# A change to a kernel

A Trainium2 kernel in raw Bass. Each change is traced through the code before it is run; then its result is given, and at the end why.

## The inputs

From the reference program:

~~~python
D_MODEL = 2048
BATCH = 1
SEQ = 1024
DEPTH = 1
DEC_BATCH = 1
DEC_SEQ = 32
PAST_LEN = 512
CHUNK = 64
HEAD_DIM = 64
MIX_WIDTH = D_MODEL
N_HEADS_TOTAL = MIX_WIDTH // HEAD_DIM
H_A = 3 * N_HEADS_TOTAL // 8
H_B = 3 * N_HEADS_TOTAL // 8
H_B_KV = H_B // 3
H_C = N_HEADS_TOTAL - H_A - H_B
W_A = H_A * HEAD_DIM
W_B = H_B * HEAD_DIM
KV_B = H_B_KV * HEAD_DIM
W_C = H_C * HEAD_DIM
SB_BLOCK = 128
WINDOW = 128
B_PREV_CHUNKS = WINDOW // CHUNK
C_PREV_CHUNKS = 8
C_REACH = C_PREV_CHUNKS * CHUNK
REL_CLIP = 128
NORM_EPS = 1e-6
MASK_VALUE = -1e30
SPLIT_SIZES = (W_A, W_A, W_A, W_A, W_B, KV_B, KV_B, W_B, W_C, W_C, W_C, W_C)
D_IN = sum(SPLIT_SIZES)
kernel_name = 'hybrid_streaming_sb_swa_chunkband_step'
_drawn_inputs = setup_inputs
def setup_inputs(seed: int = 0) -> dict:
    key = jax.random.key(seed)
    ks = jax.random.split(key, 14)
    lb, lc = min(WINDOW, PAST_LEN), min(C_REACH, PAST_LEN)
    f32 = jnp.float32
    return {
        'x_prompt': jax.random.normal(ks[0], (BATCH, SEQ, D_MODEL), f32),
        'x_sample': jax.random.normal(ks[1], (DEC_BATCH, DEC_SEQ, D_MODEL), f32),
        'cache_a_k': jax.random.normal(ks[2], (DEPTH, DEC_BATCH, PAST_LEN, H_A, HEAD_DIM), f32),
        'cache_a_v': jax.random.normal(ks[3], (DEPTH, DEC_BATCH, PAST_LEN, H_A, HEAD_DIM), f32),
        'cache_b_k': jax.random.normal(ks[4], (DEPTH, DEC_BATCH, lb, H_B_KV, HEAD_DIM), f32),
        'cache_b_v': jax.random.normal(ks[5], (DEPTH, DEC_BATCH, lb, H_B_KV, HEAD_DIM), f32),
        'cache_c_k': jax.random.normal(ks[6], (DEPTH, DEC_BATCH, lc, H_C, HEAD_DIM), f32),
        'cache_c_v': jax.random.normal(ks[7], (DEPTH, DEC_BATCH, lc, H_C, HEAD_DIM), f32),
        'norm_pre': 1.0 + 0.1 * jax.random.normal(ks[8], (DEPTH, D_MODEL), f32),
        'norm_post': 1.0 + 0.1 * jax.random.normal(ks[9], (DEPTH, D_MODEL), f32),
        'w_in': jax.random.normal(ks[10], (DEPTH, D_MODEL, D_IN), f32) * D_MODEL ** -0.5,
        'w_out': jax.random.normal(ks[11], (DEPTH, MIX_WIDTH, D_MODEL), f32) * MIX_WIDTH ** -0.5,
        'attn_sinks': 0.5 * jax.random.normal(ks[12], (DEPTH, H_B), f32),
        'rel_bias': 0.1 * jax.random.normal(ks[13], (DEPTH, H_C, 2 * REL_CLIP + 1), f32),
    }
def setup_inputs(seed=0):
    import zlib
    import numpy as np
    out = dict(_drawn_inputs(seed))
    spreads = {}
    factors = {'attn_sinks': 6.947, 'rel_bias': 7.318}
    for name, (base, spread) in spreads.items():
        noise = np.random.default_rng([zlib.crc32(name.encode()), seed]).standard_normal(out[name].shape)
        drawn = base * np.exp(spread * noise) if base else spread * noise
        out[name] = jnp.asarray(drawn.astype(out[name].dtype))
    for name, factor in factors.items():
        out[name] = (out[name] * factor).astype(out[name].dtype)
    return out
~~~

## The kernel

This version passes the check below. Parts that the changes do not touch are left out, as marked.

~~~python
from contextlib import ExitStack
import concourse.bass as bass
import numpy as np
from concourse import mybir
F32, F32R, BF16 = mybir.dt.float32, mybir.dt.float32r, mybir.dt.bfloat16
ALU, ACT, AX = mybir.AluOpType, mybir.ActivationFunctionType, mybir.AxisListType
P = 128
D = 2048
KT = D // P
SEQ, DEC, PAST = 1024, 32, 512
TOK = SEQ + DEC
GROUPS = 3
GN = TOK // GROUPS
DH = 64
CHUNK = 64
H_A, H_B, H_BKV, H_C = 12, 12, 4, 8
W_A, W_B, KV_B, W_C = H_A * DH, H_B * DH, H_BKV * DH, H_C * DH
NA, NB, NC = H_A // 2, H_BKV // 2, H_C // 2
REP = H_B // H_BKV
WINDOW, CLIP = 128, 128
EPS = 1e-6
# ... lines 22 to 24 left out
A_Q, A_K, A_V, A_G = 0, W_A, 2 * W_A, 3 * W_A
# ... lines 26 to 29 left out
PIECE = 512
RING = 4
TILES = 4 * NA + (2 + 2 * REP) * NB + 4 * NC
PAIRS = NA + REP * NB + NC
TT = SEQ // P
TR = 7
GATE_PARTS = 8
BQ = 4 * P
# ... lines 38 to 51 left out
def build(nc, x_prompt, x_sample, cache_a_k, cache_a_v, cache_b_k, cache_b_v, cache_c_k, cache_c_v,
          norm_pre, norm_post, w_in, w_out, attn_sinks, rel_bias, alibi,
          y_prompt, y_sample, ak_p, av_p, ak_s, av_s, bk_p, bv_p, bk_s, bv_s, ck_p, cv_p, ck_s, cv_s):
    ctx = ExitStack()
    with ctx:
        def sb(name, shape, dt=F32):
            return ctx.enter_context(nc.sbuf_tensor(name, shape, dt))
        def sem(name):
            return ctx.enter_context(nc.semaphore(name))
        act_hi_t = sb("act_hi", [P, KT * TOK + P - DEC], F32R)
        act_lo_t = sb("act_lo", [P, KT * TOK + P - DEC], F32R)
        act_hi = act_hi_t[:, 0:KT * TOK].rearrange("p (k t) -> p k t", k=KT)
        act_lo = act_lo_t[:, 0:KT * TOK].rearrange("p (k t) -> p k t", k=KT)
        w_raw = sb("w_raw", [P, RING, PIECE])
        w_hi = sb("w_hi", [P, RING, PIECE], F32R)
        w_lo = sb("w_lo", [P, RING, PIECE], F32R)
        arena = sb("arena", [P, 11616])
        at = [0]
        def cut(n):
            at[0] += n
            return arena[:, at[0] - n:at[0]]
        kT = cut(TOK + P - DEC)
        qT, gT, oT = cut(TOK), cut(TOK), cut(TOK)
        v_nat = cut(9 * P).rearrange("p (b c) -> p b c", b=9)
        kc = cut(4 * P).rearrange("p (b c) -> p b c", b=4)
        vc = cut(4 * P).rearrange("p (b c) -> p b c", b=4)
        kcT = cut(4 * P)
        work0 = at[0]
        work = cut(4608)
        k_nat = work[:, 0:9 * P].rearrange("p (b c) -> p b c", b=9)
        e_buf = [work[:, 512 * i:512 * i + 512] for i in (0, 1)]
        sp_buf = [work[:, 512 * i:512 * i + 512] for i in (2, 3)]
        r_buf = [work[:, 512 * i:512 * i + 512] for i in (4, 5)]
        wt_buf = [work[:, 512 * i:512 * i + 512] for i in (6, 7)]
# ... lines 86 to 93 stand in the diff
                 [w_raw[:, 2 * i:2 * i + 2, :].rearrange("p a b -> p (a b)") for i in (0, 1)]]
        mask_c = sb("mask_c", [P, 640])
        ident = sb("ident", [P, P])
        neg_tri = sb("neg_tri", [P, P])
        neg_ones = sb("neg_ones", [P, P])
        ident_b = sb("ident_b", [P, P], BF16)
        mask_b = sb("mask_b", [P, P], BF16)
        small = sb("small", [P, 170])
        ssq, var = small[:, 0:9], small[:, 9:18]
# ... lines 103 to 112 stand in the diff
        X = 3
        O_BANK = 7
# ... lines 115 to 121 stand in the diff
        consts = sem("consts")
        rel_in, ext_made, ext_out, toep_out = sem("rel_in"), sem("ext_made"), sem("ext_out"), sem("toep_out")
        raw_in = [sem(f"raw_in{i}") for i in range(RING)]
        hi_made, lo_made, piece_used = sem("hi_made"), sem("lo_made"), sem("piece_used")
        proj_done, proj_out = sem("proj_done"), sem("proj_out")
        tr_done, tr_out = sem("tr_done"), sem("tr_out")
        kc_in, vc_in = sem("kc_in"), sem("vc_in")
        k_stored, v_stored, cache_moved = sem("k_stored"), sem("v_stored"), sem("cache_moved")
        z_ready, e_ready, e_capped, l_ready = sem("z_ready"), sem("e_ready"), sem("e_capped"), sem("l_ready")
        sp_ready, r_ready, t_done, w_ready, pv_done = (sem(n) for n in ("sp_ready", "r_ready", "t_done", "w_ready", "pv_done"))
        gate_exp, gate_made = sem("gate_exp"), sem("gate_made")
        o_done, mix_made, mix_stored = sem("o_done"), sem("mix_made"), sem("mix_stored")
        bias_in, bias_made = sem("bias_in"), sem("bias_made")
        s_ready, s_biased, p_exp, den_made, p_normed = (sem(n) for n in ("s_ready", "s_biased", "p_exp", "den_made", "p_normed"))
        pt_done, pt_out, bpv_done = sem("pt_done"), sem("pt_out"), sem("bpv_done")
        mixed_in = [sem(f"mixed_in{i}") for i in range(4)]
        mx_hi, mx_lo = sem("mx_hi"), sem("mx_lo")
        post_in = [sem("post_in0"), sem("post_in1")]
        y_done, y_sq, y_out = sem("y_done"), sem("y_sq"), sem("y_out")
        yv_sum, yv_var, yv_std, yv_rstd = (sem(n) for n in ("yv_sum", "yv_var", "yv_std", "yv_rstd"))
        res_in = [sem("res_in0"), sem("res_in1")]
        fin_made, y_stored = sem("fin_made"), sem("y_stored")
        w_in_v = w_in[0].rearrange("(k p) c -> p k c", p=P)
        w_out_v = w_out[0].rearrange("(k p) c -> p k c", p=P)
        CONSTS = 9
        passed = {e.engine: sem(f"passed_{n}") for n, e in (("pe", nc.tensor), ("dve", nc.vector), ("pool", nc.gpsimd))}
        def a_tile(i, n):
            return 4 * i + n
        def b_tile(b, n):
            return 4 * NA + (2 + 2 * REP) * b + n
        def c_tile(c, n):
            return 4 * NA + (2 + 2 * REP) * NB + 4 * c + n
        def stored(kind, i, r=0):
            if kind == "a":
                return 16 * i + 1
            if kind == "b":
                return 16 * NA + 32 * (REP * i + r) + 1
# ... lines 159 to 167 left out
        TOKSETS = ((0, 1, 2, 3), (4, 5, 6, 7, 8))
# ... lines 169 to 178 left out
        def _(sp):
            def cols(T, base, halves=None):
                for q in range(4):
                    if not (isinstance(T, int) and T == 0):
                        sp.wait_ge(lo_made, 4 * T + q - 3)
                    dst = w_raw[:, q, :].rearrange("p (k c) -> p k c", k=4)
                    if halves is None:
                        sp.dma_start(dst, w_in_v[:, 4 * q:4 * q + 4, bass.ds(base, P)]).then_inc(raw_in[q], 16)
                    else:
                        for s, b in enumerate(halves):
                            sp.dma_start(dst[:, :, 64 * s:64 * s + 64],
                                         w_in_v[:, 4 * q:4 * q + 4, bass.ds(b, 64)]).then_inc(raw_in[q], 8 * 2)
            def caches(kind, i):
                _, pair, kv = numbers(kind, i)
                if not isinstance(i, int) or kind != "a" or i > 0:
# ... lines 194 to 196 left out
                for cache, dst, s in ((ck, kc, kc_in), (cv, vc, vc_in)):
                    src = cache[0, 0].rearrange("(b p) h d -> p b (h d)", p=P)
                    sp.dma_start(dst[:, 0:nb, :], src[:, :, bass.ds(P * i, P)]).then_inc(s, 16)
            def store(kind, i, which):
# ... lines 201 to 203 left out
                src, s = ((k_nat, k_stored), (v_nat, v_stored))[which]
# ... lines 205 to 207 left out
                sp.dma_start(prompt[0, 0].rearrange("(b p) h d -> p b (h d)", p=P)[:, :, bass.ds(P * i, P)],
                             src[:, (SEQ - keep) // P:8, :]).then_inc(s, 16)
                sp.dma_start(sample[0, 0].rearrange("t h d -> t (h d)")[total - DEC:total, bass.ds(P * i, P)],
                             src[0:DEC, 8, :]).then_inc(s, 16)
            def store_mixed(pair, rows):
                sp.wait_ge(mix_made, 3 * pair + 4)
                n = P // len(rows)
                for s, row in enumerate(rows):
                    sp.dma_start(mixed_d[bass.ds(row, n), :], oT[n * s:n * s + n, :]).then_inc(mix_stored, 16)
            def unit_a(i, nxt):
                caches("a", i)
                cols(a_tile(i, 1), A_V + P * i)
                cols(a_tile(i, 2), A_Q + P * i)
                cols(a_tile(i, 3), A_G + P * i)
                store("a", i, 0)
# ... lines 223 to 238 stand in the diff
            sp.dma_start(toep_d, bass.AP(ext_d, P - 1, [[384, H_C], [-1, P], [1, 2 * P]])).then_inc(toep_out, 16)
            sp.wait_ge(x_lo, 4 * (TT + 1))
            unit_a(0, lambda: cols(a_tile(1, 0), A_K + P))
            with sp.Fori(1, NA - 1) as i:
                unit_a(i, lambda: cols(a_tile(i + 1, 0), A_K + P * i + P))
            unit_a(NA - 1, lambda: cols(b_tile(0, 0), B_K))
            for b in range(NB):
                caches("b", b)
                cols(b_tile(b, 1), B_V + P * b)
                for r in range(REP):
                    h0 = 2 * REP * b + r
                    pair = NA + REP * b + r
                    cols(b_tile(b, 2 + 2 * r), None, [B_Q + DH * h0, B_Q + DH * (h0 + REP)])
                    if r == 1:
                        store("b", b, 1)
                    if r:
                        store_mixed(pair - 1, [W_A + DH * (h0 - 1), W_A + DH * (h0 - 1 + REP)])
                    sp.wait_ge(o_done, 3 * pair)
                    for s in (0, 1):
                        sp.dma_start(bias[:, s, 0:2 * P], alibi[h0 + REP * s]).then_inc(bias_in, 16)
                        sp.dma_start(sink_in[:, s:s + 1],
                                     attn_sinks[0, h0 + REP * s:h0 + REP * s + 1].partition_broadcast(P)).then_inc(bias_in, 16)
                    cols(b_tile(b, 3 + 2 * r), None, [B_G + DH * h0, B_G + DH * (h0 + REP)])
                    if r == 0:
                        store("b", b, 0)
                if b + 1 < NB:
                    cols(b_tile(b + 1, 0), B_K + P * (b + 1))
                else:
                    cols(c_tile(0, 0), C_K)
                store_mixed(pair, [W_A + DH * h0, W_A + DH * (h0 + REP)])
            def unit_c(c, nxt):
                caches("c", c)
                cols(c_tile(c, 1), C_V + P * c)
                cols(c_tile(c, 2), C_Q + P * c)
                for s in (0, 1):
                    sp.dma_start(bias[:, s, 3 * P:5 * P], toep_d[bass.ds(2 * c + s, 1)].rearrange("o q k -> (o q) k")).then_inc(bias_in, 16)
                cols(c_tile(c, 3), C_G + P * c)
                store("c", c, 0)
                if nxt:
                    cols(c_tile(c + 1, 0), C_K + P * c + P)
                else:
                    for k in range(RING):
                        out_piece(0, 0, k)
                store("c", c, 1)
                if not nxt:
                    sp.wait_ge(proj_done, 3 * TILES)
                    sp.wait_ge(mix_stored, MIX_ALL - 16)
                    for j in range(4):
                        mixed_load(4 * j, min(4 * j + 4, KT - 1), mixed_in[j])
                store_mixed(NA + REP * NB + c, [W_A + W_B + P * c])
            def out_piece(g, n, k):
                pc = P3 + KT * NCH * g + KT * n + k
                sp.wait_ge(lo_made, pc - 3)
                sp.dma_start(w_raw[:, k % RING, :], w_out_v[:, k, bass.ds(PIECE * n, PIECE)]).then_inc(raw_in[k % RING], 16)
# ... lines 293 to 301 left out
            def gain_chunk(g, n):
                if not (g == 0 and n < 2):
                    sp.wait_ge(y_out, out_count(NCH * g + n - 1))
                sp.dma_start(post_gain[n % 2], norm_post[0, PIECE * n:PIECE * n + PIECE].partition_broadcast(P)).then_inc(post_in[n % 2], 16)
            def residual(g, e):
# ... lines 307 to 310 left out
                if tt < TT:
                    sp.dma_start(x_res[g][half], x_prompt[0, P * tt:P * tt + P, c]).then_inc(res_in[half], 16)
                else:
                    sp.dma_start(x_res[g][half][0:DEC, :], x_sample[0, :, c]).then_inc(res_in[half], 16)
            halves = 2 * len(TOKSETS[0])
            for g in range(2):
                for n in range(NCH):
                    gain_chunk(g, n)
                    for k in range(RING, KT):
# ... lines 320 to 325 left out
                    elif g == 0:
                        for k in range(RING):
                            out_piece(1, 0, k)
                        residual(0, 0)
                        residual(0, 1)
            sp.wait_ge(lo_made, P3 + 2 * KT * NCH)
            for e in range(halves, 2 * (TT + 1)):
                residual(1, e)
        @block.tensor
        def _(pe):
            mm = nc.tensor.matmul
            def wait_for(s, value, apart):
                if apart:
# ... lines 339 to 385 stand in the diff
                    if lot == 4:
                        pe.wait_ge(tr_out, TR * kvn + g + 1)
                    if g < 2:
                        for n in range(4):
                            t = 4 * g + n
                            last = nc.tensor.transpose(bank(b, P, P, P * n), src[:, P * t:P * t + P], ident[:, :])
                    else:
                        last = nc.tensor.transpose(bank(b, P, DEC), src[:, SEQ:TOK], ident[:, :])
                    last.then_inc(tr_done, 1)
            def turn_cache(kvn, nb):
                pe.wait_ge(kc_in, 16 * (kvn + 1))
                for n in range(nb):
                    last = nc.tensor.transpose(bank(X + 3, P, P, P * n), kc[:, n, :], ident[:, :])
                last.then_inc(tr_done, 1)
            def stick_breaking(i, T, pair, kvn):
                pe.wait_ge(proj_out, 3 * (T + 2) + 6)
                pe.wait_ge(tr_out, TR * kvn + TR)
                base = NSTEP_A * i
                def scores(t):
                    zb = X + t % 4
                    if t >= 4:
                        pe.wait_ge(w_ready, base + t - 3)
                    if t < len(A_STEPS):
                        j, h, kt, c0, _ = A_STEPS[t]
                        hp = slice(DH * h, DH * h + DH)
                        last = mm(bank(zb, BQ - c0, P, c0), kT[hp, P * kt:P * kt + P], qT[hp, BQ * j + c0:BQ * j + BQ],
                                  start=True, stop=False, skip_group_check=True)
                        if kt >= 4 * j:
                            last = mm(bank(zb, P, P, c0), ident_b[:, :], mask_b[:, :], start=False, stop=False,
                                      skip_group_check=True)
                    else:
                        h = t - len(A_STEPS)
                        hp = slice(DH * h, DH * h + DH)
                        for blk in range(5):
                            keys = kcT[hp, P * blk:P * blk + P] if blk < 4 else kT[hp, SEQ:SEQ + P]
                            mm(bank(zb, DEC, P, DEC * blk), keys, qT[hp, SEQ:TOK], start=(blk == 0), stop=False,
                               skip_group_check=True)
                        last = mm(bank(zb, DEC, P, DEC * 4), ident_b[:, :], mask_b[:, 0:DEC],
                                  start=False, stop=False, skip_group_check=True)
                    last.then_inc(z_ready, 1)
                def suffix(t):
# ... lines 427 to 429 left out
                    if t < len(A_STEPS):
                        j, h, kt, c0, pos = A_STEPS[t]
                        last = mm(bank(zb, BQ - c0, P, c0), neg_tri[:, :], sp_t[:, c0:BQ], start=False, stop=(pos == 0),
                                  skip_group_check=True)
                        if pos:
                            pe.wait_ge(r_ready, R_BEFORE[-1] * i + R_BEFORE[t])
                            c1 = A_STEPS[t - 1][3]
                            last = mm(bank(zb, BQ - c1, P, c1), neg_ones[:, :], r_buf[pos % 2][:, c1:BQ],
                                      start=False, stop=True, skip_group_check=True)
                    else:
                        mm(bank(zb, 5 * DEC), neg_tri[:, :], sp_t[:, 0:5 * DEC], start=False, stop=False,
                           skip_group_check=True)
                        for blk in range(1, 5):
                            later = sp_t[:, DEC * blk:DEC * blk + DEC].unsqueeze(1).broadcast_to([P, blk, DEC])
                            last = mm(bank(zb, DEC * blk), neg_ones[:, :], later, start=False, stop=(blk == 4),
                                      skip_group_check=True)
                    last.then_inc(t_done, 1)
                def values(t):
# ... lines 448 to 451 left out
                    if t < len(A_STEPS):
                        j, h, kt, c0, pos = A_STEPS[t]
                        hp = slice(DH * h, DH * h + DH)
                        last = mm(ps[hp, 512 * O_BANK + c0:512 * O_BANK + BQ], v_nat[:, kt, hp], wt[:, c0:BQ],
                                  start=(pos == 0), stop=(kt == 0), skip_group_check=True)
                    else:
                        h = t - len(A_STEPS)
                        hp = slice(DH * h, DH * h + DH)
                        for blk in range(5):
                            rows = P if blk < 4 else DEC
                            v = vc[:, blk, hp] if blk < 4 else v_nat[0:DEC, 8, hp]
                            last = mm(ps[hp, 512 * O_BANK:512 * O_BANK + DEC], v, wt[0:rows, DEC * blk:DEC * blk + DEC],
                                      start=(blk == 0), stop=(blk == 4), skip_group_check=True)
                    last.then_inc(o_done if t in ENDS_A else pv_done, 1)
                pe.wait_ge(vc_in, 16 * (kvn + 1))
                pe.wait_ge(proj_out, 3 * (T + 3) + 6)
# ... lines 468 to 474 left out
            def band(n, nb, T, pair, kvn):
                pe.wait_ge(proj_out, 3 * T + 6)
                pe.wait_ge(tr_out, TR * kvn + TR)
                pe.wait_ge(vc_in, 16 * (kvn + 1))
                pe.wait_ge(proj_out, 3 * T + 9)
# ... lines 480 to 483 left out
                def scores(t):
# ... lines 485 to 489 left out
                    if m < TT:
                        nk = keys_of(m)
                        k0 = P * (m + 1) - nk
                        for c in range(0, nk, 512):
                            w = min(512, nk - c)
                            last = mm(bank(sb_, w, P, c), qT[hp, P * m:P * m + P], kT[hp, k0 + c:k0 + c + w],
                                      start=True, stop=True, skip_group_check=True)
                    else:
                        mm(bank(sb_, nc_keys, DEC), qT[hp, SEQ:TOK], kcT[hp, 0:nc_keys], start=True, stop=True,
                           skip_group_check=True)
                        last = mm(bank(sb_, DEC, DEC, nc_keys), qT[hp, SEQ:TOK], kT[hp, SEQ:TOK],
                                  start=(nc_keys == 512), stop=True, skip_group_check=True)
                    last.then_inc(s_ready, 1)
                def turn_p(t):
# ... lines 504 to 508 left out
                    if m < TT:
                        for c in range(keys_of(m) // P):
                            last = nc.tensor.transpose(bank(0, P, P, P * c), s[:, P * c:P * c + P], ident[:, :])
                    else:
                        for c in range(nc_keys // P):
                            nc.tensor.transpose(bank(0, DEC, P, DEC * c), s[0:DEC, P * c:P * c + P], ident[0:DEC, 0:DEC])
                        c = nc_keys // P
                        last = nc.tensor.transpose(bank(0, DEC, DEC, DEC * c), s[0:DEC, nc_keys:nc_keys + DEC],
                                                   ident[0:DEC, 0:DEC])
                    last.then_inc(pt_done, 1)
                def values(t):
# ... lines 520 to 525 left out
                    if m < TT:
                        nk = keys_of(m) // P
                        out = ps[hp, 512 * O_BANK + P * (m % 4):512 * O_BANK + P * (m % 4) + P]
                        for c in range(nk):
                            last = mm(out, v_nat[:, m + 1 - nk + c, hp], pT[:, P * c:P * c + P],
                                      start=(c == 0), stop=(c == nk - 1), skip_group_check=True)
                    else:
                        out = ps[hp, 512 * O_BANK:512 * O_BANK + DEC]
                        for c in range(nc_keys // P):
                            mm(out, vc[:, c, hp], pT[:, DEC * c:DEC * c + DEC], start=(c == 0), stop=False,
                               skip_group_check=True)
                        c = nc_keys // P
                        last = mm(out, v_nat[0:DEC, 8, hp], pT[0:DEC, DEC * c:DEC * c + DEC], start=False, stop=True,
                                  skip_group_check=True)
                    last.then_inc(o_done if t in ENDS_B else bpv_done, 1)
                pe.wait_ge(proj_out, 3 * T + 9)
                for t in range(NSTEP_B + 3):
                    if t < NSTEP_B:
                        scores(t)
                    if 0 <= t - 2 < NSTEP_B:
                        turn_p(t - 2)
                    if 0 <= t - 3:
                        values(t - 3)
            def key_values(kind, T, kvn):
                project(T)
                project(T + 1)
                pe.wait_ge(proj_out, 3 * T + 6)
                turn_rows(kT, kvn, 0)
                turn_cache(kvn, 1 if kind == "b" else 4)
                project(T + 2)
                pe.wait_ge(proj_out, 3 * (T + 1) + 6)
                turn_rows(oT, kvn, 4)
                project(T + 3)
            with pe.Fori(0, NA) as i:
                T, pair, kvn = numbers("a", i)
                key_values("a", T, kvn)
                stick_breaking(i, T, pair, kvn)
            with pe.Fori(0, NB) as b:
                T, pair, kvn = numbers("b", b)
                key_values("b", T, kvn)
                for r in range(REP):
                    if r:
                        project(T + 2 + 2 * r)
                        project(T + 3 + 2 * r)
                    band(REP * b + r, 2, T + 2 + 2 * r, pair + r, kvn)
            with pe.Fori(0, NC) as c:
                T, pair, kvn = numbers("c", c)
                key_values("c", T, kvn)
                band(REP * NB + c, 5, T + 2, pair, kvn)
            pe.wait_ge(mix_made, 3 * PAIRS + 1)
            def out_chunk(g, n, first, last_chunk=False):
                toks = TOKSETS[g]
                ends = LAST_PIECES if last_chunk else END_PIECES
                by_piece = [(k, j) for k in range(KT - ends) for j in range(len(toks))]
                by_tile = [(k, j) for j in range(len(toks)) for k in range(KT - ends, KT)]
                for k, j in by_piece + by_tile:
                    if j == 0:
                        if first:
                            pe.wait_ge(mx_lo, k + 1)
                        pe.wait_ge(lo_made, P3 + KT * (NCH * g + n) + k + 1)
                    if k == 0 and not first:
                        before = (0, NCH * len(TOKSETS[0]))[g] + len(toks) * n + j - len(toks) + 1
                        if g == 1 and isinstance(n, int) and n == 0:
                            before = min(j + 1, len(TOKSETS[0])) + (NCH - 1) * len(TOKSETS[0])
                        pe.wait_ge(y_out, before)
                    th = act_hi_t[:, TOK * k + P * toks[j]:TOK * k + P * toks[j] + P]
                    tl = act_lo_t[:, TOK * k + P * toks[j]:TOK * k + P * toks[j] + P]
                    mm(bank(j), th, w_hi[:, k % RING, :], start=(k == 0), stop=False)
                    mm(bank(j), th, w_lo[:, k % RING, :], start=False, stop=False)
                    last = mm(bank(j), tl, w_hi[:, k % RING, :], start=False, stop=(k == KT - 1))
                    if k == KT - 1:
                        last.then_inc(y_done, 1)
                    elif j == len(toks) - 1:
                        last.then_inc(piece_used, 1)
            out_chunk(0, 0, True)
            with pe.Fori(1, NCH) as n:
                out_chunk(0, n, False)
            out_chunk(1, 0, False)
            with pe.Fori(1, NCH - 1) as n:
                out_chunk(1, n, False)
            out_chunk(1, NCH - 1, False, True)
# ... lines 607 to 638 stand in the diff
                    if q < 3:
                        act.wait_ge(piece_used, 3 * T + q + 1)
                    else:
                        act.wait_ge(proj_done, 3 * T + 3)
                    fn(w_hi[:, q, :], w_raw[:, q, :], ACT.Copy).then_inc(hi_made, 1)
            def rows_out(dst, kvn, lot):
                for g in range(3):
                    act.wait_ge(tr_done, TR * kvn + lot + g + 1)
                    if g < 2:
                        fn(dst[:, 4 * g:4 * g + 4, :], bank(X + g).rearrange("p (b c) -> p b c", b=4),
                           ACT.Copy).then_inc(tr_out, 1)
                    else:
                        fn(dst[0:DEC, 8, :], bank(X + g, P, DEC), ACT.Copy).then_inc(tr_out, 1)
            def keys_out(kind, kvn):
# ... lines 653 to 655 left out
                act.wait_ge(tr_done, TR * kvn + 4)
                fn(kcT[:, 0:P * nb], bank(X + 3, P * nb), ACT.Copy).then_inc(tr_out, 1)
# ... lines 658 to 660 left out
            def gate(T, pair, kvn, st):
                act.wait_ge(proj_out, 3 * T + 6)
                act.wait_ge(tr_done, TR * kvn + TR)
                act.wait_ge(mix_stored, st)
                fn(oT[:, :], gT[:, :], ACT.Exp, scale=-1.0).then_inc(gate_exp, 1)
# ... lines 666 to 670 left out
            def stick_breaking(i, pair, kvn):
# ... lines 672 to 675 left out
                for t in range(NSTEP_A + 2):
                    if t < NSTEP_A:
# ... lines 678 to 681 left out
                        fn(e_buf[t % 2][:, a:b], bank(X + t % 4, b - a, P, a), ACT.Exp).then_inc(e_ready, 1)
                    u = t - 1
                    if 0 <= u < NSTEP_A:
                        a, b = span(u)
                        act.wait_ge(e_capped, base + u + 1)
                        fn(e_buf[u % 2][:, a:b], e_buf[u % 2][:, a:b], ACT.Ln, bias=1.0).then_inc(l_ready, 1)
                    u = t - 2
                    if u >= 0:
# ... lines 690 to 693 left out
                        fn(wt_buf[u % 2][:, a:b], bank(X + u % 4, b - a, P, a), ACT.Exp).then_inc(w_ready, 1)
            def band(n, nb, pair):
                base = NSTEP_B * n
                ncb = 1 if nb == 2 else 4
                for t in range(NSTEP_B + 2):
                    if t < NSTEP_B:
# ... lines 700 to 704 left out
                        fn(s, s, ACT.Exp, bias=neg_max[0:rows, t:t + 1], scale=-1.0,
                           accum_out=row_sum[0:rows, t:t + 1]).then_inc(p_exp, 1)
                    u = t - 2
                    if u >= 0:
# ... lines 709 to 712 left out
                        if m < TT:
                            nk = P * min(m + 1, nb)
                            fn(pT_buf[u % 2][:, 0:nk], bank(0, nk), ACT.Copy).then_inc(pt_out, 1)
                        else:
                            c = DEC * ncb
                            fn(pT_buf[u % 2][:, 0:c], bank(0, c), ACT.Copy)
                            fn(pT_buf[u % 2][0:DEC, c:c + DEC], bank(0, DEC, DEC, c), ACT.Copy).then_inc(pt_out, 1)
# ... lines 720 to 763 left out
            def mixed_hi(k):
                act.wait_ge(mixed_in[k // 4], 16 if k < KT - 1 else 32)
                fn(act_hi[:, k, :], act_lo[:, k, :].bitcast(F32), ACT.Copy).then_inc(mx_hi, 1)
            for k in range(4):
                mixed_hi(k)
            def std_of(tt):
                rows = P if tt < TT else DEC
                act.wait_ge(yv_var, tt + 1)
                fn(std_y[0:rows, tt:tt + 1], var_y[0:rows, tt:tt + 1], ACT.Sqrt).then_inc(yv_std, 1)
            def squares(g, n, j):
                rows = P if TOKSETS[g][j] < TT else DEC
                act.wait_ge(y_done, out_count(NCH * g + n) + j + 1)
                fn(y[0:rows, j, PIECE * n:PIECE * n + PIECE], bank(j, 512, rows), ACT.Square,
                   accum_out=ssq_y[0:rows, 4 * TOKSETS[g][j] + n:4 * TOKSETS[g][j] + n + 1]).then_inc(y_sq, 1)
            def next_hi(g, n, k):
                act.wait_ge(raw_in[k % RING], R3 + 16 * (4 * (NCH * g + n) + k // 4) + 32)
                if k < KT - 1:
                    act.wait_ge(piece_used, 3 * TILES + (KT - 1) * (NCH * g + n) + k + 1)
                else:
                    act.wait_ge(y_done, out_count(NCH * g + n + 1))
                fn(w_hi[:, k % RING, :], w_raw[:, k % RING, :], ACT.Copy).then_inc(hi_made, 1)
            for g in (0, 1):
                for n in range(NCH):
# ... lines 787 to 806 left out
                    for k in range(KT - END_PIECES, KT):
# ... lines 808 to 810 left out
        def _(dve):
            v = nc.vector
            for g in range(GROUPS):
                v.memset(small[:, 150 + g:151 + g], 0.0).then_inc(proj_out, 1)
            v.memset(small[:, 155:156], 0.0).then_inc(mix_made, 1)
            v.memset(kT[:, TOK:TOK + P - DEC], 0.0)
            v.memset(act_hi_t[:, KT * TOK:].bitcast(F32), 0.0)
            v.memset(act_lo_t[:, KT * TOK:].bitcast(F32), 0.0)
            dve.wait_ge(rel_in, 16)
            v.tensor_copy(ext[:, 0:P], tab[:, 2 * CLIP:2 * CLIP + 1].broadcast_to([H_C, P])).then_inc(ext_made, 1)
            v.tensor_copy(ext[:, P:P + 2 * CLIP], tab[:, 2 * CLIP - 1::-1]).then_inc(ext_made, 1)
            dve.wait_ge(gain_in, 16)
            def refined_rstd(r, var_, s, n):
                t = newton[0:r.shape[0], :]
                v.reciprocal(r, r).then_inc(s, 1)
                dve.wait_ge(s, 4 * n + 1)
                v.scalar_tensor_tensor(t, r, var_, r, ALU.mult, ALU.mult).then_inc(s, 1)
                dve.wait_ge(s, 4 * n + 2)
                v.tensor_scalar(t, t, -0.5, 1.5, ALU.mult, ALU.add).then_inc(s, 1)
# ... lines 830 to 866 stand in the diff
                        for g in range(GROUPS):
                            dve.wait_ge(proj_done, 3 * T + g + 1)
                            d = dst[:, GN * g:GN * g + GN]
                            if scale is None:
                                v.tensor_copy(d, bank(g, GN)).then_inc(proj_out, 1)
                            else:
                                v.tensor_scalar(d, bank(g, GN), scale, None, ALU.mult).then_inc(proj_out, 1)
                    low(4 * T + 4 + q, q)
            def make_gate(pair, c):
                part = slice(TOK // GATE_PARTS * c, TOK // GATE_PARTS * (c + 1))
                made = 3 * GATE_PARTS * pair + 3 * c
                dve.wait_ge(gate_exp, pair + 1)
                v.tensor_scalar(oT[:, part], oT[:, part], 1.0, None, ALU.add).then_inc(gate_made, 1)
                dve.wait_ge(gate_made, made + 1)
                v.reciprocal(oT[:, part], oT[:, part]).then_inc(gate_made, 1)
                dve.wait_ge(gate_made, made + 2)
                v.tensor_tensor(gT[:, part], gT[:, part], oT[:, part], ALU.mult).then_inc(gate_made, 1)
            def mix(pair, n):
# ... lines 885 to 887 left out
                v.tensor_tensor(oT[:, a:b], bank(O_BANK, b - a), gT[:, a:b], ALU.mult).then_inc(mix_made, 1)
# ... lines 889 to 912 left out
            def band(n, nb, pair):
                base = NSTEP_B * n
                ncb = 1 if nb == 2 else 4
                for t in range(NSTEP_B + 1):
                    if t == 11:
                        mix(pair, 0)
                    if t < NSTEP_B:
# ... lines 920 to 930 left out
                        v.tensor_tensor_reduce(out=s_buf[t % 3][0:rows, 0:nk], in0=bank(X + 2 * (t % 2), nk, rows),
                                               in1=bias[0:rows, h, a:a + nk], scale=-1.0,
                                               scalar=neg_sink[0:rows, h:h + 1] if nb == 2 else -NEG,
                                               op0=ALU.add, op1=ALU.min, accum_out=neg_max[0:rows, t:t + 1]).then_inc(s_biased, 1)
# ... lines 935 to 937 left out
                    if u >= 0:
# ... lines 939 to 946 left out
                        v.tensor_scalar(s, s, r, None, ALU.mult).then_inc(p_normed, 1)
# ... lines 948 to 957 left out
            with dve.Fori(0, NB) as b:
# ... lines 959 to 962 left out
                for r in range(REP):
                    tile(T + 2 + 2 * r, qT, SCALE)
                    tile(T + 3 + 2 * r, gT)
                    dve.wait_ge(bias_in, 64 * (REP * b + r + 1))
                    v.tensor_scalar(neg_sink[:, :], sink_in[:, :], -1.0, None, ALU.mult).then_inc(bias_made, 1)
# ... lines 968 to 970 left out
            with dve.Fori(0, NC) as c:
# ... lines 972 to 977 left out
                dve.wait_ge(bias_in, 64 * REP * NB + 32 * c + 32)
                for h in (0, 1):
                    v.tensor_scalar(bias[:, h, 0:3 * P], mask_c[:, 0:3 * P], bias[:, h, 3 * P:3 * P + 1], None, ALU.add)
                    last = v.tensor_tensor(bias[:, h, 4 * P:5 * P], bias[:, h, 4 * P:5 * P], mask_c[:, 4 * P:5 * P], ALU.add)
                last.then_inc(bias_made, 1)
# ... lines 983 to 992 left out
            def with_gain(g, n, j):
# ... lines 994 to 996 left out
                v.tensor_tensor(y[0:rows, j, PIECE * n:PIECE * n + PIECE], bank(j, 512, rows),
                                post_gain[n % 2][0:rows, :], ALU.mult).then_inc(y_out, 1)
# ... lines 999 to 1134 left out
~~~

## The check

Each version is built for the chip and then run in the instruction-level simulator with its race detector on. The run must end, and the outputs must be finite and agree with the reference within bounds. A version can fail by a data race, a semaphore race, a deadlock, NaN or inf, wrong values, a read of memory that it has not written, or a refusal by the build. The simulator fills memory that was never written with NaN and refuses most reads of bytes that still belong to an earlier tile. The race detector takes semaphore waits and drains, with what follows from them, as order. Queue order serves between TensorE's matmuls and transposes, except in the row-tile case below; on another engine it does not order a compute instruction's write after an earlier compute instruction's read, whatever the distance. It also counts as data races, when nothing orders them, two engines on one PSUM bank and 32-partition quadrant, reads included; two matmuls from different row tiles of one tiling mode into one bank and quadrant; and two Pool instructions in which different Q7 cores both read or both write the same 16 partitions, the cores being counted from each operand's start partition. A wait on an engine's compute instruction covers its earlier compute instructions. Most reads of SBUF or PSUM bytes last written under another tensor's name are refused, padding included.

## Change 1, to the kernel above

~~~diff
--- before.py
+++ after.py
@@ -86,8 +86,9 @@
         s_buf = [work[:, 640 * i:640 * i + 640] for i in (0, 1, 2)]
         pT_buf = [work[:, 640 * i:640 * i + 640] for i in (3, 4)]
         bias = work[:, 3200:4480].rearrange("p (h c) -> p h c", h=2)
-        x_t = [arena[:, 1152 + D * i:1152 + D * i + D] for i in (0, 1)]
-        pre_gain = arena[:, 1152 + 2 * D:1152 + 3 * D]
+        x_t = [arena[:, 1152 + D * i:1152 + D * i + D] for i in range(3)]
+        pre_gain = arena[:, 1152 + 3 * D:1152 + 4 * D]
+        squares_x = arena[:, 1152 + 4 * D:1152 + 4 * D + D // 2].bitcast(BF16)
         y = arena[:, 0:5 * D].rearrange("p (t c) -> p t c", t=5)
         post_gain = [arena[:, 5 * D + 512 * i:5 * D + 512 * i + 512] for i in (0, 1)]
         x_res = [[arena[:, 4 * D + 1024 * i:4 * D + 1024 * i + 1024] for i in (0, 1)],
@@ -103,10 +104,10 @@
         neg_max, row_sum, rden = (small[:, 20 + 18 * i:38 + 18 * i] for i in range(3))
         sink_in, neg_sink = small[:, 92:94], small[:, 94:96]
         ssq_y = small[:, 96:132]
-        std_x, std_y, newton = small[:, 141:143], small[:, 160:169], small[:, 144:145]
+        std_x, std_y, newton = small[:, 141:144], small[:, 160:169], small[:, 144:145]
         var_y = small[:, 132:141]
-        tab = work[0:H_C, 2048:2048 + 2 * CLIP + 1]
-        ext = work[0:H_C, 2560:2560 + 384]
+        tab = arena[0:H_C, 10400:10400 + 2 * CLIP + 1]
+        ext = arena[0:H_C, 10400 + 2 * P + 8:10400 + 2 * P + 8 + 384]
         ps = ctx.enter_context(nc.psum_tensor("ps", [P, 8 * 512], F32))
         def bank(b, n=512, r=P, c=0):
             return ps[0:r, 512 * b + c:512 * b + c + n]
@@ -115,7 +116,7 @@
         mixed_d = nc.dram_tensor("mixed_scratch", (D, TOK), F32, kind="Internal").ap()
         ext_d = nc.dram_tensor("rel_ext", (H_C, 384), F32, kind="Internal")
         toep_d = nc.dram_tensor("rel_toeplitz", (H_C, P, 2 * P), F32, kind="Internal").ap()
-        x_in = [sem("x_in0"), sem("x_in1")]
+        x_in = [sem(f"x_in{i}") for i in range(3)]
         gain_in = sem("gain_in")
         x_sq, x_var, x_std, x_rstd, x_norm = (sem(n) for n in ("x_sq", "x_var", "x_std", "x_rstd", "x_norm"))
         xt_done, x_hi, x_lo = sem("xt_done"), sem("x_hi"), sem("x_lo")
@@ -223,16 +224,17 @@
                 nxt()
                 store("a", i, 1)
                 store_mixed(i, [P * i])
-            sp.dma_start(x_t[0], x_prompt[0, 0:P, :]).then_inc(x_in[0], 16)
-            sp.dma_start(x_t[1], x_prompt[0, P:2 * P, :]).then_inc(x_in[1], 16)
-            sp.dma_start(pre_gain, norm_pre[0].partition_broadcast(P)).then_inc(gain_in, 16)
-            cols(0, A_K)
-            with sp.Fori(0, TT // 2 - 1) as i:
-                for s in (0, 1):
-                    sp.wait_ge(xt_done, 4 * (2 * i + s) + 4)
-                    sp.dma_start(x_t[s], x_prompt[0, bass.ds(P * (2 * i + 2 + s), P), :]).then_inc(x_in[s], 16)
-            sp.wait_ge(xt_done, 4 * (TT - 2) + 4)
-            sp.dma_start(x_t[0][0:DEC, :], x_sample[0]).then_inc(x_in[0], 16)
+            for t in range(TT + 1):
+                if t >= 3:
+                    sp.wait_ge(xt_done, 4 * (t - 3) + 4)
+                if t < TT:
+                    sp.dma_start(x_t[t % 3], x_prompt[0, P * t:P * t + P, :]).then_inc(x_in[t % 3], 16)
+                else:
+                    sp.dma_start(x_t[t % 3][0:DEC, :], x_sample[0]).then_inc(x_in[t % 3], 16)
+                if t == 0:
+                    sp.dma_start(pre_gain, norm_pre[0].partition_broadcast(P)).then_inc(gain_in, 16)
+                if t == 2:
+                    cols(0, A_K)
             sp.wait_ge(ext_made, 2)
             sp.dma_start(ext_d.ap(), ext).then_inc(ext_out, 16)
             sp.wait_ge(ext_out, 16)
@@ -339,47 +341,53 @@
                     wait_apart(pe, s, value)
                 else:
                     pe.wait_ge(s, value)
-            def x_tile(t, s, rows):
+            def x_tile(t):
+                rows = P if t < TT else DEC
                 for g in range(4):
-                    b = (0, 1, 2, 7)[g]
                     pe.wait_ge(x_norm, t + 1)
-                    if not (isinstance(t, int) and t == 0):
+                    if t:
                         pe.wait_ge(x_lo, 4 * t + g - 3)
                     for c in range(4):
-                        last = nc.tensor.transpose(ps[:, 512 * b + rows * c:512 * b + rows * c + rows],
-                                                   x_t[s][0:rows, P * (4 * g + c):P * (4 * g + c) + P],
+                        last = nc.tensor.transpose(bank(X + g, rows, P, rows * c),
+                                                   x_t[t % 3][0:rows, P * (4 * g + c):P * (4 * g + c) + P],
                                                    ident[0:rows, 0:rows])
                     last.then_inc(xt_done, 1)
-            pe.wait_ge(consts, CONSTS)
-            x_tile(0, 0, P)
-            x_tile(1, 1, P)
-            with pe.Fori(1, TT // 2) as i:
-                x_tile(2 * i, 0, P)
-                x_tile(2 * i + 1, 1, P)
-            x_tile(TT, 0, DEC)
-            pe.wait_ge(x_lo, 4 * (TT + 1))
+            def product(g, q):
+                for kk in range(4):
+                    k = 4 * q + kk
+                    wh, wl = w_hi[:, q, P * kk:P * kk + P], w_lo[:, q, P * kk:P * kk + P]
+                    ah, al = act_hi[:, k, GN * g:GN * g + GN], act_lo[:, k, GN * g:GN * g + GN]
+                    mm(bank(g, GN), wh, ah, start=(k == 0), stop=False)
+                    mm(bank(g, GN), wh, al, start=False, stop=False)
+                    last = mm(bank(g, GN), wl, ah, start=False, stop=(k == KT - 1))
+                return last
             def project(T):
                 for q in range(4):
                     pe.wait_ge(lo_made, 4 * T + q + 1)
                     for g in range(GROUPS):
                         if q == 0:
                             pe.wait_ge(proj_out, 3 * T + g + 1)
-                        for kk in range(4):
-                            k = 4 * q + kk
-                            wh, wl = w_hi[:, q, P * kk:P * kk + P], w_lo[:, q, P * kk:P * kk + P]
-                            ah, al = act_hi[:, k, GN * g:GN * g + GN], act_lo[:, k, GN * g:GN * g + GN]
-                            mm(bank(g, GN), wh, ah, start=(k == 0), stop=False)
-                            mm(bank(g, GN), wh, al, start=False, stop=False)
-                            last = mm(bank(g, GN), wl, ah, start=False, stop=(k == KT - 1))
+                        last = product(g, q)
                         if q == 3:
                             last.then_inc(proj_done, 1)
                     if q < 3:
                         last.then_inc(piece_used, 1)
-            def turn(src, b, blocks, rows, cols, sem_at):
-                for n, c in enumerate(blocks):
-                    last = nc.tensor.transpose(ps[0:cols, 512 * b + P * n:512 * b + P * n + P if rows == P else 512 * b + P * n + rows],
-                                               src(c), ident[0:rows, 0:rows])
-                last.then_inc(tr_done, 1)
+            def first_project(g):
+                pe.wait_ge(x_lo, 4 * (3 * g + 3))
+                pe.wait_ge(proj_out, g + 1)
+                for q in range(4):
+                    pe.wait_ge(lo_made, q + 1)
+                    last = product(g, q)
+                    if q == 3:
+                        last.then_inc(proj_done, 1)
+                    elif g == GROUPS - 1:
+                        last.then_inc(piece_used, 1)
+            pe.wait_ge(consts, CONSTS)
+            for t in range(TT + 1):
+                x_tile(t)
+                if t in (3, 6):
+                    first_project(t // 3 - 1)
+            first_project(GROUPS - 1)
             def turn_rows(src, kvn, lot):
                 for g in range(3):
                     b = X + g
@@ -607,32 +615,27 @@
         @block.scalar
         def _(act):
             fn = nc.scalar.activation
-            def x_std_of(t, s, rows, cs):
-                act.wait_ge(x_in[s], cs)
-                fn(ps[0:rows, 512 * X:512 * X + D], x_t[s][0:rows, :], ACT.Square,
-                   accum_out=ssq[0:rows, s:s + 1]).then_inc(x_sq, 1)
+            def x_std_of(t):
+                rows = P if t < TT else DEC
+                act.wait_ge(x_in[t % 3], 16 * (t // 3 + 1))
+                fn(squares_x[0:rows, :], x_t[t % 3][0:rows, :], ACT.Square, accum_out=ssq[0:rows, t:t + 1]).then_inc(x_sq, 1)
                 act.wait_ge(x_var, t + 1)
-                fn(std_x[0:rows, s:s + 1], var[0:rows, s:s + 1], ACT.Sqrt).then_inc(x_std, 1)
-            def x_high(t, rows):
+                fn(std_x[0:rows, t % 3:t % 3 + 1], var[0:rows, t:t + 1], ACT.Sqrt).then_inc(x_std, 1)
+            def x_high(t):
+                rows = P if t < TT else DEC
                 for g in range(4):
                     act.wait_ge(xt_done, 4 * t + g + 1)
-                    b = (0, 1, 2, 7)[g]
-                    fn(act_hi[:, 4 * g:4 * g + 4, bass.ds(P * t, rows)],
-                       bank(b, 4 * rows).rearrange("p (k t) -> p k t", k=4), ACT.Copy).then_inc(x_hi, 1)
-            x_std_of(0, 0, P, 16)
-            with act.Fori(0, TT // 2 - 1) as i:
-                x_std_of(2 * i + 1, 1, P, 16 * i + 16)
-                x_high(2 * i, P)
-                x_std_of(2 * i + 2, 0, P, 16 * i + 32)
-                x_high(2 * i + 1, P)
-            x_std_of(TT - 1, 1, P, 16 * (TT // 2))
-            x_high(TT - 2, P)
-            x_std_of(TT, 0, DEC, 16 * (TT // 2) + 16)
-            x_high(TT - 1, P)
-            x_high(TT, DEC)
-            for q in range(4):
-                act.wait_ge(raw_in[q], 16)
-                fn(w_hi[:, q, :], w_raw[:, q, :], ACT.Copy).then_inc(hi_made, 1)
+                    fn(act_hi[:, 4 * g:4 * g + 4, P * t:P * t + rows],
+                       bank(X + g, 4 * rows).rearrange("p (k t) -> p k t", k=4), ACT.Copy).then_inc(x_hi, 1)
+            x_std_of(0)
+            for t in range(TT + 1):
+                if t < TT:
+                    x_std_of(t + 1)
+                x_high(t)
+                if t == 1:
+                    for q in range(4):
+                        act.wait_ge(raw_in[q], 16)
+                        fn(w_hi[:, q, :], w_raw[:, q, :], ACT.Copy).then_inc(hi_made, 1)
             def split(T, raw):
                 for q in range(4):
                     act.wait_ge(raw_in[q], raw)
@@ -830,37 +833,34 @@
                 dve.wait_ge(s, 4 * n + 3)
                 v.tensor_tensor(r, r, t, ALU.mult).then_inc(s, 1)
                 dve.wait_ge(s, 4 * n + 4)
-            def x_scale(t, s, rows):
+            def x_scale(t):
+                rows = P if t < TT else DEC
+                r, var_ = std_x[0:rows, t % 3:t % 3 + 1], var[0:rows, t:t + 1]
                 dve.wait_ge(x_sq, t + 1)
-                v.tensor_scalar(var[0:rows, s:s + 1], ssq[0:rows, s:s + 1], 1.0 / D, EPS, ALU.mult, ALU.add).then_inc(x_var, 1)
+                v.tensor_scalar(var_, ssq[0:rows, t:t + 1], 1.0 / D, EPS, ALU.mult, ALU.add).then_inc(x_var, 1)
                 dve.wait_ge(x_std, t + 1)
-                refined_rstd(std_x[0:rows, s:s + 1], var[0:rows, s:s + 1], x_rstd, t)
-                v.scalar_tensor_tensor(x_t[s][0:rows, :], x_t[s][0:rows, :], std_x[0:rows, s:s + 1], pre_gain[0:rows, :],
+                refined_rstd(r, var_, x_rstd, t)
+                v.scalar_tensor_tensor(x_t[t % 3][0:rows, :], x_t[t % 3][0:rows, :], r, pre_gain[0:rows, :],
                                        ALU.mult, ALU.mult).then_inc(x_norm, 1)
-            def x_low(t, rows):
+            def x_low(t):
+                rows = P if t < TT else DEC
                 for g in range(4):
                     dve.wait_ge(x_hi, 4 * t + g + 1)
-                    b = (0, 1, 2, 7)[g]
-                    v.tensor_tensor(act_lo[:, 4 * g:4 * g + 4, bass.ds(P * t, rows)],
-                                    bank(b, 4 * rows).rearrange("p (k t) -> p k t", k=4),
-                                    act_hi[:, 4 * g:4 * g + 4, bass.ds(P * t, rows)].bitcast(F32),
+                    v.tensor_tensor(act_lo[:, 4 * g:4 * g + 4, P * t:P * t + rows],
+                                    bank(X + g, 4 * rows).rearrange("p (k t) -> p k t", k=4),
+                                    act_hi[:, 4 * g:4 * g + 4, P * t:P * t + rows].bitcast(F32),
                                     ALU.subtract).then_inc(x_lo, 1)
-            x_scale(0, 0, P)
-            with dve.Fori(0, TT // 2 - 1) as i:
-                x_scale(2 * i + 1, 1, P)
-                x_low(2 * i, P)
-                x_scale(2 * i + 2, 0, P)
-                x_low(2 * i + 1, P)
-            x_scale(TT - 1, 1, P)
-            x_low(TT - 2, P)
-            x_scale(TT, 0, DEC)
-            x_low(TT - 1, P)
-            x_low(TT, DEC)
             def low(pc, q):
                 dve.wait_ge(hi_made, pc + 1)
                 v.tensor_tensor(w_lo[:, q, :], w_raw[:, q, :], w_hi[:, q, :].bitcast(F32), ALU.subtract).then_inc(lo_made, 1)
-            for q in range(4):
-                low(q, q)
+            x_scale(0)
+            for t in range(TT + 1):
+                if t < TT:
+                    x_scale(t + 1)
+                x_low(t)
+                if t == 1:
+                    for q in range(4):
+                        low(q, q)
             def tile(T, dst, scale=None):
                 for q in range(4):
                     if q == 3:
~~~

### Trace

1. The diff, in order.
 - Arena views: three `x_t` slots, `pre_gain` moved, new `squares_x` (bf16 view).
 - `std_x` becomes three columns; `tab` and `ext` move to arena column 10400 on.
 - `x_in` becomes three semaphores.
 - SP: the load loop is unrolled, and `cols(0, A_K)` follows load 2.
 - PE: `x_tile` uses banks 3 to 6 instead of 0, 1, 2, 7. `product` is factored out, `first_project(g)` is interleaved with the tiles, and `turn` is deleted.
 - ACT: squares go to SBUF, the loop is unrolled, and weight split 0 sits at t = 1.
 - DVE: `ssq`/`var` are indexed by t, the loop is unrolled, and `low(0..3)` sits at t = 1.

2. Arena columns. `kT` is 0..1152, `qT` to 2208, `gT` to 3264, `oT` to 4320, `v_nat` to 5472, `kc` to 5984, `vc` to 6496, `kcT` to 7008, `work` to 11616. New: `x_t` 1152..3200, 3200..5248, 5248..7296; `pre_gain` 7296..9344; `squares_x` 9344..10368; `tab` 10400..10657; `ext` 10664..11048. The new views are disjoint and all inside 11616. 1024 fp32 columns give 2048 bf16 elements, matching the 2048 columns of `x_t`. In `small`, `std_x` is 141..144, between `var_y` (ends 141) and `newton` (144).

3. Is `squares_x` legal? ScalarE writes SBUF bf16, the start is element-aligned, and `accum_out` is an fp32 column of `ssq`. The Trainium skill says the accumulator adds the fp32 results, so the bf16 output does not narrow the sum. Nothing reads the squares. Two consecutive squares overwrite the same bytes, but ACT waits `x_var, t + 1` in between, and DVE posts that only after `x_sq, t + 1`. Ordered.

4. Load slots. For t = 3, SP waits `xt_done` 4, that is tile 0, slot 0. For t = 5 it waits 12 (tile 2, slot 2). For t = 8 it waits 24 (tile 5, slot 2). ACT waits `16 * (t // 3 + 1)`: t = 2 gives 16, t = 5 gives 32, t = 8 gives 48, and slot 2 receives loads 2, 5 and 8. A slot's next DMA is issued only after PE read the tile. That read follows `x_norm`, and `x_norm` follows ACT's wait through `x_sq`, so two in-flight DMAs cannot fill one count. The WAR against ACT's square and DVE's in-place scaling is covered by the same chain.

5. Norm chain. DVE writes `var` column t, ACT's Sqrt waits `x_var` t+1, and DVE waits `x_std` t+1. This also orders DVE's own later read of `var_`. Could ACT overwrite `std_x[t % 3]` while tile t−3 still uses it? ACT's wait for `x_var` t+1 covers DVE's earlier `x_norm` instructions, t−3 included. `newton` is reused only after `dve.wait_ge(s, 4 * n + 4)`.

6. Banks 3 to 6 under `x_tile`. For t = 1, g = 0 PE waits `x_lo` 1; for t = 8, g = 3 it waits 32. Each is DVE's read of that bank for the previous tile, which itself waited for ACT's `x_hi`. ACT and DVE therefore never meet on a bank. The squares, which formerly occupied these banks, are gone from PSUM. `bank(X + g, rows, P, rows * c)` ends at column 512 for rows = 128 and at 128 for rows = 32, matching `bank(X + g, 4 * rows)`.

7. Token coverage of `first_project`. g = 0 reads tokens 0..351, tiles 0 to 2, with `x_lo` 12. g = 1 reads 352..703, tiles 2 to 5, with 24. g = 2 reads 704..1055, tiles 5 to 8, with 36. Each wait is exactly the last low write needed, and it follows the high writes. `lo_made` 1..4 covers `w_hi` and `w_lo`.

8. Does PE reading `act_hi` race with ACT writing a later tile? While g = 0 runs, ACT may write tile 3, tokens 384..511; g = 0 stops at 351 in each k. While g = 1 runs, tile 6 starts at 768 against 703. The sets are byte-disjoint, though interleaved across k. A detector on bounding boxes would object, but the two half-column DMAs in `cols` (`dst[:, :, 64 * s:64 * s + 64]`) interleave in the same way with no wait between them in the passing kernel, so the comparison must be exact.

9. Deadlock. PE at t = 3 finishes `x_tile(3)` and waits for `x_lo` 12 and `lo_made` 4. `x_tile(3)` needs `x_norm` 4, from DVE's `x_scale(3)` at its t = 2. That needs ACT's `x_std_of(3)`, hence load 3, hence tile 0 transposed: available. `lo_made` needs DVE t = 1 after `x_low(1)`, which needs ACT's split after `x_high(1)`, hence `raw_in` 16 from SP at t = 2, before any SP wait. At t = 6, `x_tile(6)` needs `x_lo` 21..24, from `x_low(5)`, which waits for nothing in `first_project(1)`. At the end `x_low(8)` gives 36, and neither ACT nor DVE waits on `proj_done` before it. No cycle.

10. Counts after tile 0. `first_project` posts `proj_done` three times, and `piece_used` three times, only at g = 2 for q < 3. That equals `project(0)`. ACT's next split waits `piece_used` q+1 or `proj_done` 3, so `w_hi[:, q]` is overwritten only after all three groups used it. DVE's next `low` follows via `hi_made`. SP's `cols(1)` waits `lo_made` q+1, past both readers of `w_raw`. The accumulation groups use separate banks 0, 1, 2, each started at k = 0 and finished before the next; the transposes between them go to banks 3 to 6. DVE drains banks 0 to 2 in its tile 0, guarded by `proj_done`.

11. Later users of the moved regions. `caches("a", 0)` loads `kc`/`vc` at 5472..6496, now over slot 2. SP has waited `x_lo` 36, which follows the last transpose of tile 8 from slot 2. DVE writes `oT` (over slot 1) only after `project(1)`, behind `first_project(2)`. `k_nat` lies at 7008..8160, over slot 2 and `pre_gain`, and ACT writes it after `tr_done`, past every norm. The first `turn_rows` in banks 3 to 5 follows `x_lo` 36.

12. `tab` and `ext` now lie under `wt_buf` (10080..11104) and `bias`. The read of `ext` ends at `sp.wait_ge(ext_out, 16)`, before SP issues the columns of tile 1; ACT's first `wt_buf` write depends on those through `raw_in`. `tab` is read by DVE before `ext_made`. The `tab` load and the Pool stream are left out. The load takes its view by name, and `ext` is filled in 0..384 by the two printed copies.

13. `turn` has no printed caller; `turn_rows` and `turn_cache` transpose directly. Callers in omitted lines cannot be checked.

14. Weighing. No fault follows from the printed lines. The riskiest new access is PE reading `act_hi`/`act_lo` during later tiles' writes, closed by `pe.wait_ge(x_lo, 4 * (3 * g + 3))` and disjoint token ranges. Residual risk is an unseen user of the moved `work` columns, or the width-changing bitcast. The forecast is a pass.

Verdict before the run: it passes the check (chance of passing: 86 in 100).

### Result

The version failed with a data race.

~~~text
RaceCondition: Single-core race (core 0)
READ(w_hi) without proper synchronization with prior op WRITE(w_hi) which is Activation instruction #59, but this READ is only synchronized with Activation instructions through #58.
Prior Instruction I-7187 : ACT Activation wait:S[piece_used]>=R[Activation_tmp_7184] out=[dt.float32r@w_hi_set:[[2048, 128], [1, 512]]] in=[dt.float32@w_raw_set:[[2048, 128], [1, 512]], 0, 1, 0] func=ActivationFunctionType.Copy  update:S[hi_made]++1
Current Instruction I-1523 :  PE Matmult wait:S[proj_out]>=R[PE_tmp_1520] out=[dt.float32@ps_set:[[4096, 128], [1, 352]]] in=[dt.float32r@act_hi_set:[[16992, 128], [1, 352]], dt.float32r@w_hi_set:[[2048, 128], [1, 128]]] start_tensor_calc=True stop_tensor_calc=False tile_size=(128, 128) tile_position=(0, 0) 
~~~

## Trying a fix

The message names a PE matmul in a `project` with a wait on `proj_out`, and ACT's 59th instruction, a copy into `w_hi` behind `piece_used`. ACT issues 18 norm instructions, 36 `x_high` copies and 4 copies of split 0: 58. Instruction 59 is thus the first split of tile 1. The added `first_project` already multiplies tile 0 and posts its `piece_used` and `proj_done`, which releases that split. But `with pe.Fori(0, NA) as i:` still reaches `project(T)` with T = 0 through `key_values`. Its old counts of `lo_made` and `proj_out` pass at once, so it rereads weights under replacement and would post tile 0's counts again. A repair must omit only this second product. Peeling unit 0 makes T the integer 0, testable at build; all later units must keep `project(T)`.

~~~diff
--- before.py
+++ after.py
@@ -556,5 +556,6 @@
                         values(t - 3)
             def key_values(kind, T, kvn):
-                project(T)
+                if not (isinstance(T, int) and T == 0):
+                    project(T)
                 project(T + 1)
                 pe.wait_ge(proj_out, 3 * T + 6)
@@ -565,8 +566,11 @@
                 turn_rows(oT, kvn, 4)
                 project(T + 3)
-            with pe.Fori(0, NA) as i:
+            def unit_a(i):
                 T, pair, kvn = numbers("a", i)
                 key_values("a", T, kvn)
                 stick_breaking(i, T, pair, kvn)
+            unit_a(0)
+            with pe.Fori(1, NA) as i:
+                unit_a(i)
             with pe.Fori(0, NB) as b:
                 T, pair, kvn = numbers("b", b)
~~~

Tile 0 is now multiplied once, so its weights are free when `piece_used` and `proj_done` say so, and `project(1)` is the next user of banks 0 to 2, behind `proj_out` 4 to 6. Every later count is as before. The new risk is that unit 0 is built with integers, and left-out lines of `numbers`, `wait_apart` or `stick_breaking` may not suit them; a fault in the moved arena views may also have been hidden. A pass is likely. Chance of passing: 85 in 100.

The patched version passed the check.

The pass confirms that the repeated product was the fault and that integer unit 0 builds. The patched version was not run on a chip. The patch cures it and adds no wait, keeping all of the change at the price of a second copy of unit A in PE's stream. "the next user" of the banks is PE's next writer; DVE drains them first.

## Why change 1 failed

The deciding rule, that waits must order a read against another engine's write of the same bytes, comes from the check's message. Before the change `project(0)` was PE's only reader of tile 0's weights and posted the counts that free them. A chip would be harmed: the Trainium skill calls unsynchronised concurrent access between engines a real hazard, and DVE's `tile(1, …)` would take the repeat's `proj_done` for tile 1.

The trace in hindsight. Step 10 went wrong. It says the three `proj_done` posts and three `piece_used` posts of `first_project` are a count that "equals `project(0)`", and so assumed that `first_project` replaces that call. The callers of `project` were never listed, although step 13 looked for those of `turn`. Running the first trip of the A loop would have shown the call still there.

Step 10's claim that `w_hi[:, q]` is overwritten only after its uses fails for that second pass. So does its claim that DVE's drain of banks 0 to 2 is guarded by `proj_done`: the second pass writes those banks again on `proj_out` 1 to 3, which do not wait for that drain.

Step 11 leans on the same assumption. It says that DVE writes `oT` only after `project(1)`, but the repeat posts `proj_done` 4 to 6, which lets that write start before `project(1)`.

Step 14's "No fault follows from the printed lines" is false: `first_project`, `key_values` and the loop from 0 are all printed. The `act_hi` read that it named as the riskiest access is not where the failure lay. The patched version keeps that read and passed. The counts of slots, banks and token ranges in steps 2, 4, 6 and 7 hold on recount.

To carry over. When a change hoists the first trip of a loop's work into a new function, run the unchanged loop's first trip too. Check that the old call no longer runs on that trip, or that its waits and posts still fit a second run.
